# A change to a kernel

A Trainium2 kernel in raw Bass. Each change is traced through the code before it is run; then its result is given, and at the end why.

## The inputs

From the reference program:

~~~python
D_MODEL = 1024
BATCH = 1
SEQ = 512
DEPTH = 1
HGRN_EXPAND = 128
HGRN_WIDTH = D_MODEL
HGRN_HEADS = HGRN_WIDTH // HGRN_EXPAND
HGRN_HEAD_V = HGRN_WIDTH // HGRN_HEADS
HGRN_CHUNK = 16
POOL_WINDOWS = (2, 4, 8, 16)
POOL_GROUPS = len(POOL_WINDOWS)
POOL_WIDTH = D_MODEL
POOL_GROUP_DIM = POOL_WIDTH // POOL_GROUPS
D_FF = 4 * D_MODEL
IN_COLS = 4 * HGRN_WIDTH + POOL_WIDTH + 2 * D_MODEL
DEEPNORM_ALPHA = (2.0 * DEPTH) ** 0.25
DEEPNORM_BETA = (8.0 * DEPTH) ** -0.25
LN_EPS = 1e-5
RMS_EPS = 1e-6
DEPTH_2 = 2
HEAD_DIM = 64
FOX_HEADS = 8
RET_HEADS = 8
FOX_WIDTH = FOX_HEADS * HEAD_DIM
RET_WIDTH = RET_HEADS * HEAD_DIM
EVEN_MIX_WIDTH = FOX_WIDTH + RET_WIDTH
FOX_Q_BLOCK = 128
RET_CHUNK = 128
EVEN_SIZES = (FOX_WIDTH, FOX_WIDTH, FOX_WIDTH, FOX_HEADS, RET_WIDTH, RET_WIDTH, RET_WIDTH, EVEN_MIX_WIDTH)
EVEN_IN = sum(EVEN_SIZES)
EVEN_SPLITS = tuple(int(v) for v in np.cumsum(EVEN_SIZES)[:-1])
NSA_HEADS = 16
NSA_KV_GROUPS = 4
N_BRANCH = 3
CMP_BLOCK = 32
def setup_inputs(seed=0):
    out = dict(first_inputs(seed))
    for name, value in second_inputs(seed + 1).items():
        if name != "x":
            out[name + "_2"] = value
    return out
def setup_inputs(seed=0):
    import zlib
    import numpy as np
    out = dict(_drawn_inputs(seed))
    spreads = {}
    factors = {'lb_logits': 5.079,
     'hgrn_norm_g': 6.294,
     'pool_scale': 3.667,
     'even_b_f_2': 41.875,
     'even_gn_g_2': 2.906,
     'odd_norm_g_2': 3.447,
     'odd_b_gate_2': 7.003,
     'odd_pe_k_2': 8.0,
     'odd_pe_v_2': 3.591}
    for name, (base, spread) in spreads.items():
        noise = np.random.default_rng([zlib.crc32(name.encode()), seed]).standard_normal(out[name].shape)
        drawn = base * np.exp(spread * noise) if base else spread * noise
        out[name] = __import__('jax').numpy.asarray(drawn.astype(out[name].dtype))
    for name, factor in factors.items():
        out[name] = (out[name] * factor).astype(out[name].dtype)
    return out
~~~

## The kernel

This version passes the check below. Parts that the changes do not touch are left out, as marked.

~~~python
from contextlib import ExitStack
import numpy as np
import concourse.bass as bass
from concourse import mybir
F32 = mybir.dt.float32
U32 = mybir.dt.uint32
F16 = mybir.dt.float16
BF16 = mybir.dt.bfloat16
ALU = mybir.AluOpType
ACT = mybir.ActivationFunctionType
AX_X = mybir.AxisListType.X
RMAX = bass.bass_isa.ReduceOp.max
P = 128
SEQ = 512
DM = 1024
TT = SEQ // P
KC = DM // P
SLOTW = 256
# ... lines 19 to 22 left out
LEAST = 2.0 ** -100
HEADS_H = 8
CH = 16
D_FF = 4 * DM
HD = 64
# ... lines 28 to 33 stand in the diff
ALPHA = 2.0 ** 0.25
BIG = 1e30
def bf16_bits(x):
    u = np.ascontiguousarray(x, np.float32).view(np.uint32).astype(np.uint64)
    return ((u + 0x7FFF + ((u >> 16) & 1)) >> 16).astype(np.uint16)
# ... lines 39 to 42 left out
def constants():
    p = np.arange(P)
    c = {}
    c["ident"] = np.eye(P, dtype=np.float32)
    c["ones"] = np.ones((P, P), np.float32)
    c["half_mean"] = np.kron(np.eye(2), np.full((HD, HD), 1.0 / HD)).astype(np.float32)
# ... lines 49 to 70 left out
    tok = (np.arange(TT)[None, :] * P + p[:, None])[:, :, None]
# ... lines 72 to 85 left out
    both = np.stack([up, dn])
# ... lines 87 to 92 left out
    return bass.AP(tensor=x.tensor, offset=x.offset + first, ap=[list(x.ap[0]), [step, TT], [1, width]])
def slopes():
    return [float(np.float32(2.0 ** (-8.0 * (h + 1) / NH))) for h in range(NH)]
def build(nc, a, out):
# ... lines 97 to 99 left out
    with ctx:
# ... lines 101 to 107 left out
        slab = [sb(f"slab{i}", [P, 8, SEQ]) for i in range(6)]
        side = sb("side", [P, 18, SEQ])
        res = side[:, 0:8, :].rearrange("p (t h) n -> p t (h n)", t=TT)
        scr = sb("scr", [P, 6, SEQ])
        ident = sb("ident", [P, P])
# ... lines 113 to 125 left out
        bgate = sb("bgate", [P, 48])
        gates = sb("gates", [P, TT, 48])
# ... lines 128 to 136 left out
        hbias = sb("hbias", [P, 4])
        bank = ctx.enter_context(nc.psum_tensor("bank", [P, 8, SEQ], F32))
        ps = [bank[:, i, :] for i in range(8)]
        SA, SB = ps[0:4], ps[4:8]
        block = ctx.enter_context(nc.Block())
        stream = []
        PAIRED = {"o1", "dn3", "oe", "oo"}
        def cols(w, c0, n=SLOTW):
            return w[:, c0:c0 + n].rearrange("(k p) n -> p k n", p=P)
        def add(key, w, c0, n, tiles=2):
            for i, c in enumerate(range(0, n, SLOTW)):
                m = min(SLOTW, n - c)
                last = 15 if key in PAIRED and i == 2 else tiles * (i + 1)
# ... lines 150 to 162 left out
        MLP = [("up", 0), ("up", 1), ("dn", 0), ("up", 2), ("dn", 1), ("up", 3), ("dn", 2), ("dn", 3)]
# ... lines 164 to 173 left out
        add("qr", W, 1544, 512)
        add("kr", W, 2056, 512)
        add("vr", W, 2568, 512, 4)
        add("ze", W, 3080, 1024)
        add("oe", a["even_w_out_2"][0], 0, 1024, 4)
# ... lines 179 to 191 stand in the diff
        add("oo", a["odd_w_out_2"][0], 0, 1024, 4)
        SPLIT = {"pool", "gb", "f", "q", "v", "og", "ga", "wa", "up0", "up1", "up2", "up3", "dn0", "dn1", "dn2", "dn3", "qf", "kf", "vf", "fl", "qr",
                 "kr", "vr", "ze", "kc", "vc", "ks", "kw", "vs", "vw", "gl", "qo", "zo"}
        split_slots = [i for i, (key, *_) in enumerate(stream) if key in SPLIT]
        NSPLIT = len(split_slots)
# ... lines 197 to 218 left out
        def split_index(key, slot=0):
            return split_slots.index(slot_at(key, slot))
        def undo(key, slot):
            n = split_index(key, slot)
            return winv[:, n:n + 1]
        QSLOTS = {key: at for key, at in (("q", 0), ("qf", 4), ("qo", 6))}
        def undo_q(key, slot):
            c = QSLOTS[key] + slot
# ... lines 227 to 234 left out
        act_chain = sem("act_chain")
        dve_chain = sem("dve_chain")
        S = {}
        mm_done, act_read, dve_read = sem("mm_done"), sem("act_read"), sem("dve_read")
        mlp = [(f"{x}{b}", {"up": 8, "dn": 16}[x]) for x, b in MLP]
        counted = {}
# ... lines 241 to 251 stand in the diff
                               ("kr", 4), ("ze", 8), ("oe", 16), ("gl", 4), ("zo", 8), ("oo", 16)]),
        ):
            n = 0
            for stage, results in stages:
                counted[stage + kind] = (s, n)
                n += results
        def s_(name):
            if name in counted:
                return counted[name][0]
            if name not in S:
                S[name] = sem(name)
            return S[name]
        def n_(name, n):
            return n + (counted[name][1] if name in counted else 0)
        def counter():
            counts = {}
            def own(s):
                counts[s] = counts.get(s, 0) + 1
                return counts[s]
# ... lines 271 to 298 left out
        xhalves = halves(xT[:, :, :])
        ghalves = halves(gateT[:, :, :])
        def hidden(b):
            x = slab[2 * (b % 2)][:, :, :]
            high = slab[4][:, 4 * (b % 2):4 * (b % 2) + 4, :].rearrange("p k n -> p (k n)").bitcast(F16)
            return x, (high.rearrange("p (k n) -> p k n", k=8), halves(x)[0])
        vtok = bytok(vslab)
        prob = slab[0]
        normed = bytok(slab[5])
        pads = side[:, 8:18, :].rearrange("p a n -> p (a n)")
        PADW = SEQ + CH
        vpad = [pads[:, i * PADW:(i + 1) * PADW] for i in (0, 1)]
        wpad = [pads[:, i * PADW:(i + 1) * PADW] for i in (2, 3)]
        frow = [side[0:8, 11 + i, :] for i in range(5)]
        sel = side[:, 16, :].rearrange("p (m n) -> p m n", n=P)
        a2 = [slab[2][:, 0:4, :], slab[2][:, 4:8, :]]
        kdup = [slab[3][:, 0:4, :], slab[3][:, 4:8, :]]
        kcmp = vtok[:, 0, 512:512 + NG * NC]
# ... lines 317 to 323 stand in the diff
        slope_row = side[:, 9, 256:SEQ].bitcast(BF16)
        w2 = [side[:, 10, 128 * i:128 * i + 128].rearrange("p (k n) -> p k n", k=2) for i in (0, 1)]
        petab = [side[:, 10, 256 + 16 * i:272 + 16 * i] for i in (0, 1)]
        def pcmp(h):
            r = h // 8 * 32
            return slab[2][r:r + NC, h % 8, :]
        SLOPE = slopes()
        class Att:
# ... lines 332 to 334 left out
            def q(self, h, t):
                r = h % 2 * HD
                return slab[0][r:r + HD, h // 2, t * P:(t + 1) * P]
# ... lines 338 to 345 left out
            def bias(self, m, e, n):
# ... lines 347 to 352 left out
        FOX, NSA = Att("fox", 8, 1), Att("nsa", NH, 2)
        SCORE_SLOTS, PROB_SLOTS, TURNED_SLOTS = 2, 4, 4
        TURN_LAG, VALUE_LAG = 3, 4
        TPB = ps[4:6]
# ... lines 357 to 359 left out
        def probs(i, e, w):
            slot = 2 * (i % PROB_SLOTS) + e
# ... lines 362 to 370 left out
        def _(sp):
            for t in range(TT):
                sp.dma_start(res[:, t, :], a["x"][0, t * P:(t + 1) * P, :]).then_inc(x_in[t], 16)
                if t == 0:
                    sp.dma_start(ident[:, :], cd["ident"]).then_inc(ident_in, 16)
            for i, (_, src, n, _) in enumerate(stream):
                if i >= NSLOT:
                    key, _, _, results = stream[i - NSLOT]
                    sp.wait_ge(s_(key + "_mm"), n_(key + "_mm", results))
                sp.dma_start(wring[:, i % NSLOT, :, 0:n], src).then_inc(w_in[i % NSLOT], 16)
        @block.gpsimd
        def _(pool):
            def load_gain(name):
                dst, src = gain[name]
# ... lines 385 to 387 left out
            for n in range(NSPLIT):
# ... lines 389 to 401 left out
                if n == split_index("up0", 3):
# ... lines 403 to 407 left out
                    pool.dma_start(slab[3][:, :, :], cd["decay"].rearrange("p (l n) -> p l n", l=8)).then_inc(s_("decay_in"), 16)
                    pool.dma_start(sel, cd["sel"].rearrange("p (l n) -> p l n", l=4)).then_inc(s_("decay_in"), 16)
                if n == split_index("kc"):
                    pool.wait_ge(s_("fox_pv"), len(FOX.steps))
                    load_gain("rms_o")
                    pool.dma_start(side[:, 8, :].bitcast(U32), cd["pick"]).then_inc(s_("nsa_in"), 16)
                    pool.dma_start(side[:, 9, 256:SEQ].bitcast(U32), cd["slope_row"]).then_inc(s_("nsa_in"), 16)
                    pool.dma_start(cdist, cd["cdist"]).then_inc(s_("nsa_in"), 16)
                    pool.dma_start(cmask, cd["cmask"]).then_inc(s_("nsa_in"), 16)
                    for i, x in enumerate("kv"):
                        pool.dma_start(w2[i], a[f"odd_w{x}2_2"][0].rearrange("(k p) n -> p k n", p=P)).then_inc(s_("nsa_in"), 16)
                        for o in range(2):
                            pool.dma_start(petab[i][HD * o:HD * o + HD, :],
                                           a[f"odd_pe_{x}_2"][0].rearrange("(k l) d -> l d k", l=2)[o],
                                           allow_slow_non_contiguous=True).then_inc(s_("nsa_in"), 16)
# ... lines 423 to 430 left out
        NSA_IN = 10 * 16
# ... lines 432 to 435 left out
        def _(pe):
            at = [0]
            def slot(key):
                i = at[0]
                assert stream[i][0] == key, (stream[i][0], key)
                at[0] += 1
                if key in SPLIT:
                    n = split_slots.index(i)
                    pe.wait_ge(s_("w_low"), n + 1)
                    return whigh[:, n % NHIGH, :, :], low_of(i)
                pe.wait_ge(w_in[i % NSLOT], 16 * (i // NSLOT + 1))
                return wring[:, i % NSLOT, :, :]
            def feat_tile(name, w, wcol, src, bank, width=P):
                (wh, wl), (xh, xl) = w, src
                for k in range(KC):
                    pe.matmul(bank, wh[:, k, wcol:wcol + width], xh[:, k, :], start=k == 0, stop=False)
# ... lines 452 to 458 stand in the diff
                        for n in range(4):
                            if chunks[0] > 0 and n == 0:
                                pe.wait_ge(*late)
                            (wh, wl), ww, bank = w[n // 2], slice(n % 2 * P, n % 2 * P + P), banks[n][:, :]
                            for k in chunks:
                                pe.matmul(bank, wh[:, k, ww], xh[:, k, :], start=k == 0, stop=False)
                                pe.matmul(bank, wh[:, k, ww], xl[:, k, :], start=False, stop=False)
                                mm = pe.matmul(bank, wl[:, k, ww], xh[:, k, :], start=False, stop=k == KC - 1)
                            if chunks[0] > 0:
                                mm.then_inc(s_(name + "_mm"), 1)
                    first = 4
                for n in range(first, nm):
                    if n >= 4:
# ... lines 472 to 477 stand in the diff
                for k in range(KC):
                    if name in SPLIT:
                        (wh, wl), (xh, xl) = w, src
                        width = bank.shape[-1]
                        pe.matmul(bank, xh[:, k, tt], wh[:, k, 0:width], start=k == 0, stop=False)
                        pe.matmul(bank, xh[:, k, tt], wl[:, k, 0:width], start=False, stop=False)
                        mm = pe.matmul(bank, xl[:, k, tt], wh[:, k, 0:width], start=False, stop=k == KC - 1)
                    else:
                        mm = pe.matmul(bank, src[:, k, tt], w[:, k, :], start=k == 0, stop=k == KC - 1)
                mm.then_inc(s_(name + "_mm"), 1)
            def tok(name, nslots, src, banks, width=SLOTW, late=None, nlate=1, between=None):
                if late:
                    w = slot(name)
                    for chunks in (range(KC - nlate), range(KC - nlate, KC)):
                        for t in range(TT):
                            if between and chunks[0] == 0 and t == 1:
                                between()
                            if chunks[0] > 0 and t == 0:
                                pe.wait_ge(*late)
                            for k in chunks:
                                mm = pe.matmul(banks[t][:, 0:width], src[:, k, t * P:(t + 1) * P], w[:, k, :],
                                               start=k == 0, stop=k == KC - 1)
                            if chunks[0] > 0:
                                mm.then_inc(s_(name + "_mm"), 1)
                for s in range(1 if late else 0, nslots):
                    w = slot(name)
                    for t in range(TT):
# ... lines 505 to 510 stand in the diff
                    n = 2 * t + h
                    if n >= len(banks):
                        pe.wait_ge(s_(name + "_ev"), n_(name + "_ev", n - 3))
                    for j in range(4):
                        mm = pe.transpose(banks[n % len(banks)][:, j * P:(j + 1) * P],
                                          src[:, t, (4 * h + j) * P:(4 * h + j + 1) * P], ident[:, :])
                    mm.then_inc(s_(name + "_mm"), 1)
            def tok_and_norm(name, src, banks, norm, nsrc, nbanks, lag, key, fbanks, late, nlate=1, between=None):
                tok(name, 2, src, banks, late=late, nlate=nlate, between=between)
                w2, w3 = slot(name), slot(name)
                for t in range(TT):
                    for s, w in enumerate((w2, w3)):
                        n = 8 + 2 * t + s
                        pe.wait_ge(s_(name + "_ev"), n_(name + "_ev", n - 3))
# ... lines 525 to 533 left out
                pe.wait_ge(s_(name + "_ev"), n_(name + "_ev", 16))
                pe.wait_ge(s_(norm + "_ev"), n_(norm + "_ev", 6))
                wh, wl = slot(key)
                xh, xl = xhalves
                for part in (slice(0, 3 * P), slice(3 * P, SEQ)):
                    if part.start > 0:
                        pe.wait_ge(s_(norm + "_y"), TT)
                        turn_tile(norm, nsrc, nbanks, TT - 1)
                        pe.wait_ge(s_(norm + "_ev"), n_(norm + "_ev", 8))
                    for m in range(2):
                        for k in range(KC):
# ... lines 545 to 547 left out
                            mm = pe.matmul(bank, wl[:, k, ww], xh[:, k, part], start=False, stop=k == KC - 1)
                        if part.start > 0:
                            mm.then_inc(s_(key + "_mm"), 1)
            def hgrn_scores(h):
                b = h % 2
                K = [side[:, 9 * b + i, :] for i in range(5)]
                Q = [qT[:, h, :]] + [side[:, 9 * b + 5 + i, :] for i in range(4)]
                for i in range(6):
# ... lines 556 to 564 left out
                    if i < 4:
                        kk, qq = (kT[:, h, :], Q[0]) if i == 0 else (K[i - 1], Q[i - 1])
                        for j in range(TT):
                            mm = pe.matmul(bank[:, j * P:(j + 1) * P], kk[:, j * P:(j + 1) * P],
                                           qq[:, j * P:(j + 1) * P], start=True, stop=True)
                    elif i == 4:
                        pe.matmul(bank[:, 0:P], K[3][:, 0:P], Q[3][:, P:2 * P], start=True, stop=True)
                        pe.matmul(bank[:, P:3 * P], K[4][:, 0:P], Q[4][:, 2 * P:4 * P], start=True, stop=True)
                        mm = pe.matmul(bank[:, 3 * P:4 * P], K[3][:, 2 * P:3 * P], Q[3][:, 3 * P:4 * P],
                                       start=True, stop=True)
                    else:
                        mm = pe.matmul(bank[:, 0:2 * P], K[4][:, P:2 * P], Q[4][:, 2 * P:4 * P], start=True, stop=True)
# ... lines 577 to 591 left out
            def attention(A):
                n, steps, N = A.name, A.steps, len(A.steps)
                for i in range(N + VALUE_LAG):
                    if i < N:
# ... lines 596 to 606 left out
                        for e in range(2):
                            mm = pe.matmul(scores(i, e)[:, 0:w], A.q(2 * m + e, t), A.k(2 * m + e, b, w), start=False, stop=True)
                        mm.then_inc(s_(n + "_sc"), 1)
                    if TURN_LAG <= i < N + TURN_LAG:
                        s = i - TURN_LAG
                        t = steps[s][2]
                        for e in range(2):
# ... lines 614 to 616 left out
                            for j in range(t + 1):
                                mm = pe.transpose(TPB[e][:, j * P:(j + 1) * P], probs(s, e, SEQ)[:, j * P:(j + 1) * P], ident[:, :])
                            mm.then_inc(s_(n + f"_tp{e}"), 1)
                    if i >= VALUE_LAG:
# ... lines 621 to 631 left out
                        for j in range(t + 1):
                            for e in range(2):
                                mm = pe.matmul(ob[e][:, t * P:(t + 1) * P], A.v(2 * m + e, b, j), turned_probs(s, e)[:, j * P:(j + 1) * P],
                                               start=n == "fox" and t == TT - 1 and j == 0, stop=True,
                                               skip_group_check=True)
                        mm.then_inc(s_(n + "_pv"), 1)
            def retention():
                def values(h):
# ... lines 640 to 643 left out
                    for j in range(TT):
                        mm = pe.matmul(SB[m % 2][r:r + HD, j * P:], vtok[:, j, 512 + h * HD:512 + (h + 1) * HD],
                                       pT(h)[:, j, j * P:], start=j == 0, stop=j == TT - 1)
                    mm.then_inc(s_("rt_pv"), 1)
# ... lines 648 to 657 left out
                for h in range(9):
                    if h < 8:
                        m, r = h // 2, h % 2 * HD
                        for j in range(TT):
# ... lines 662 to 664 left out
                            pe.matmul(SA[j][:, j * P:], slab[1][r:r + HD, 4 + m, j * P:(j + 1) * P],
                                      slab[1][r:r + HD, m, j * P:], start=True, stop=True).then_inc(s_("rt_sc"), 1)
                    if h % 2 == 1 and h >= 3:
                        means((h - 3) // 2)
                    if h >= 1:
                        values(h - 1)
                    if h % 2 == 1 and h >= 3:
# ... lines 672 to 704 stand in the diff
                    if g < NG:
                        if g >= 2:
                            pe.wait_ge(s_("cs_ev"), 4 * (g - 1))
                        for hg in range(4):
                            h = 4 * g + hg
                            r = h % 2 * HD
                            for t in range(TT):
                                c = (hg // 2 * TT + t) * NC
                                mm = pe.matmul(SA[2 * (g % 2) + hg % 2][:, c:c + NC], NSA.q(h, t), kcmp[r:r + HD, g * NC:(g + 1) * NC],
                                               start=True, stop=True)
                        mm.then_inc(s_("cs_mm"), 1)
                    if g >= 1:
                        pe.wait_ge(s_("cs_p"), g)
                        for hg in range(4):
# ... lines 719 to 721 left out
                            for t in range(TT):
                                c = (hg * TT + t) * NC
                                mm = pe.transpose(SB[n % 4][0:NC, t * P:(t + 1) * P], csc[(g - 1) % 2][:, c:c + NC], ident[:, :])
                            mm.then_inc(s_("ct_mm"), 1)
# ... lines 726 to 737 left out
            for m in range(8):
# ... lines 739 to 741 left out
                for k in range(2):
                    mm = pe.matmul(SB[m % 4][:, :], w[:, m // 2 * 2 + k, m % 2 * P:(m % 2 + 1) * P],
                                   pooledT[:, m // 2 * 2 + k, :], start=k == 0, stop=k == 1)
                mm.then_inc(s_("wp_mm"), 1)
# ... lines 746 to 778 left out
            for i, (kind, b) in enumerate(MLP):
                banks = (SA, SB)[i % 2]
                if i >= 2:
                    before, bb = MLP[i - 2]
                    pe.wait_ge(s_(f"{before}{bb}_ev"), n_(f"{before}{bb}_ev", 8 if before == "up" else 16))
# ... lines 784 to 800 left out
            feat("kr", 4, xhalves, SA)
            pe.wait_ge(s_("qr_ev"), n_("qr_ev", 4))
            tok("vr", 2, xhalves, SB)
            pe.wait_ge(s_("kr_ev"), n_("kr_ev", 4))
            feat("ze", 8, xhalves, SA)
# ... lines 806 to 808 left out
            pe.wait_ge(s_("decay_in"), 32)
            attention(FOX)
            pe.wait_ge(s_("fox_y"), 4)
            last_variances = retention()
            pe.wait_ge(s_("rt_ea"), 32)
# ... lines 814 to 831 stand in the diff
            pe.wait_ge(s_("zo_ev"), n_("zo_ev", 8))
            compressed_attention()
            pe.wait_ge(s_("ct_ev"), 16)
            pe.wait_ge(s_("ks_ev"), n_("ks_ev", 2))
            pe.wait_ge(s_("kw_ev"), n_("kw_ev", 2))
            attention(NSA)
            pe.wait_ge(s_("nsa_y"), 7)
            tok_and_norm("oo", slab[1], SA, None, None, None, 0, None, None, (s_("nsa_y"), 8))
            assert at[0] == len(stream)
        @block.scalar
        def _(act):
            own = counter()
            def ev(name, n, dst, func=ACT.Copy, bank=None, **kw):
                act.wait_ge(s_(name + "_mm"), n_(name + "_mm", n + 1))
                act.activation(dst, bank, func, **kw).then_inc(s_(name + "_ev"), 1)
                act.wait_ge(s_(name + "_ev"), own(s_(name + "_ev")))
            def root(name, kind, t):
# ... lines 849 to 851 left out
                act.activation(stat[:, t, c:c + 1], stat[:, t, c:c + 1], ACT.Sqrt, bias=eps[:, e:e + 1],
                               scale=sc).then_inc(s_(name + "_r"), 1)
# ... lines 854 to 876 left out
            def turned(name, banks, t):
                c = INPUTS.index(name)
                act.wait_ge(s_("x_scale"), c + 1)
                for h in range(2):
                    n = 2 * t + h
                    act.wait_ge(s_(name + "_mm"), n_(name + "_mm", n + 1))
                    act.activation(xhalves[0][:, 4 * h:4 * h + 4, t * P:(t + 1) * P],
                                   banks[n % len(banks)][:, :].rearrange("p (j n) -> p j n", j=4), ACT.Copy,
                                   scale=xsc[:, c:c + 1]).then_inc(s_("x_high"), 1)
            split_before = set()
            def high(i):
                if i < len(stream) and stream[i][0] in SPLIT and i not in split_before:
                    split_before.add(i)
                    n, m = split_slots.index(i), stream[i][2]
                    if n >= NHIGH:
                        key, _, _, results = stream[split_slots[n - NHIGH]]
                        act.wait_ge(s_(key + "_mm"), n_(key + "_mm", results))
                    act.wait_ge(s_("w_scale"), n + 1)
                    act.activation(whigh[:, n % NHIGH, :, 0:m], wring[:, i % NSLOT, :, 0:m], ACT.Copy,
                                   scale=wsc[:, n:n + 1]).then_inc(s_("w_high"), 1)
            def period(key, slot=0):
                high(slot_at(key, slot) + 1)
# ... lines 899 to 1073 left out
            act.activation(side[HD:HD + 8, 15, :], side[0:8, 15, :], ACT.Copy).then_inc(s_("frow_both"), 1)
            for m in range(8):
# ... lines 1076 to 1080 left out
                act.activation(scr[:, m % 2, :], SA[m % 4][:, :], ACT.Sigmoid, scale=undo("ze", m // 2)).then_inc(s_("ze_sg"), 1)
                act.wait_ge(s_("ze_sg"), own(s_("ze_sg")))
            def attention(A):
                n, steps, N = A.name, A.steps, len(A.steps)
                for i in range(N + TURN_LAG):
                    if i >= TURN_LAG:
# ... lines 1087 to 1090 left out
                        for e in range(2):
                            act.wait_ge(s_(n + f"_tp{e}"), s + 1)
                            act.activation(turned_probs(s, e)[:, 0:w], TPB[e][:, 0:w], ACT.Copy).then_inc(s_(n + f"_te{e}"), 1)
# ... lines 1094 to 1103 left out
            def pair(m):
# ... lines 1105 to 1108 left out
                act.activation(scr[:, 0, :], SB[m % 2][:, :], ACT.Copy).then_inc(s_("rt_oc"), 1)
                act.wait_ge(s_("rt_oc"), own(s_("rt_oc")))
            def pair_stats(m):
# ... lines 1112 to 1119 left out
                act.activation(scr[:, 3, :], SB[3][:, :], ACT.Sqrt, bias=eps[:, 2:3]).then_inc(s_("rt_rs"), 1)
            for h in range(8):
                for j in range(TT):
# ... lines 1123 to 1125 left out
                    act.activation(pT(h)[:, j, j * P:], SA[j][:, j * P:], ACT.Copy).then_inc(s_("rt_ea"), 1)
                    act.wait_ge(s_("rt_ea"), own(s_("rt_ea")))
                if h % 2 == 0 and h >= 2:
                    pair(h // 2 - 1)
                if h % 2 == 1 and h >= 3:
                    pair_stats((h - 3) // 2)
# ... lines 1132 to 1138 stand in the diff
                    bank = (SA, SB)[x][m]
                    for o in range(2):
                        r = slice(o * HD, o * HD + HD)
                        act.activation(a2[x][0:HD, 2 * m + o, :], bank[r, :], ACT.Copy, scale=undo(name, 0)[r, :])
# ... lines 1143 to 1169 stand in the diff
                    for o in range(2):
                        r = slice(o * HD, o * HD + HD)
                        act.activation(kdup[x][0:HD, 2 * m + o, :], (SA, SB)[x][m][r, :], ACT.Copy, scale=undo(name, 0)[r, :])
# ... lines 1173 to 1187 stand in the diff
                act.wait_ge(s_("gate"), own(s_("gate")))
            for m in range(8):
                if m % 2 == 0:
                    period("zo", m // 2)
                act.wait_ge(s_("zo_mm"), n_("zo_mm", m + 1))
                if m >= 2:
                    act.wait_ge(s_("zo_ev"), n_("zo_ev", m - 1))
                act.activation(scr[:, m % 2, :], SA[m % 4][:, :], ACT.Sigmoid, scale=undo("zo", m // 2)).then_inc(s_("zo_sg"), 1)
                act.wait_ge(s_("zo_sg"), own(s_("zo_sg")))
            for g in range(NG + 1):
                if g < NG:
                    act.wait_ge(s_("cs_d"), g + 1)
                    act.activation(csc[g % 2], csc[g % 2], ACT.Exp, scale=-1.0).then_inc(s_("cs_e"), 1)
                    act.wait_ge(s_("cs_e"), own(s_("cs_e")))
                if g >= 1:
                    for hg in range(4):
                        n = 4 * (g - 1) + hg
                        act.wait_ge(s_("ct_mm"), n + 1)
                        act.activation(pcmp(n), SB[n % 4][0:NC, :], ACT.Copy).then_inc(s_("ct_ev"), 1)
# ... lines 1207 to 1210 left out
        def _(dve):
# ... lines 1212 to 1244 left out
            def measure(i):
                if i < len(stream) and stream[i][0] in SPLIT and i not in measured:
# ... lines 1247 to 1255 left out
                    last = scale_of(wexp[:, c], wsc[:, c], winv[:, c], xinv[:, x:x + 1])
# ... lines 1257 to 1269 left out
            def before(key, slot=0):
                low(slot_at(key, slot) + 1)
            def after(key, slot=0):
                measure(slot_at(key, slot) + 2)
# ... lines 1274 to 1475 left out
            def hgrn_levels(h):
                b = h % 2
                K = [side[:, 9 * b + i, :] for i in range(5)]
                Q = [qT[:, h, :]] + [side[:, 9 * b + 5 + i, :] for i in range(4)]
# ... lines 1480 to 1634 left out
            def silu(name, dst):
                for m in range(8):
# ... lines 1637 to 1639 left out
                    dve.scalar_tensor_tensor(dst[:, m, :], SA[m % 4][:, :], undo(name, m // 2), scr[:, m % 2, :], ALU.mult,
                                             ALU.mult).then_inc(s_(name + "_ev"), 1)
# ... lines 1642 to 1644 left out
            def attention(A):
                n, steps, N = A.name, A.steps, len(A.steps)
                per = TT * A.branches
                for i in range(N + VALUE_LAG + 1):
# ... lines 1649 to 1653 left out
                    if 1 <= i < N + 1:
# ... lines 1655 to 1659 left out
                        for e in range(2):
                            pr, h = probs(s, e, (t + 1) * P), 2 * m + e
                            if n == "fox":
                                ins = dve.tensor_scalar(pr, pr, pair_stat(trec, s, e), None, ALU.mult)
                            else:
                                ins = dve.tensor_scalar(pr, pr, pair_stat(trec, s, e), gates[:, t, 3 * h + 1 + b:3 * h + 2 + b],
                                                        ALU.mult, ALU.mult)
                            ins.then_inc(s_(n + "_pn"), 1)
                    if i >= VALUE_LAG + 1 and (i - VALUE_LAG - 1) % per == per - 1:
                        pair_out(A, (i - VALUE_LAG - 1) // per)
            def pair_out(A, m):
# ... lines 1671 to 1673 left out
                dve.tensor_tensor(A.y(m), ob[:, :], slab[5][:, m, :], ALU.mult).then_inc(s_(n + "_y"), 1)
                dve.wait_ge(s_(n + "_y"), own(s_(n + "_y")))
            def retention_out(m):
# ... lines 1677 to 1680 left out
                dve.scalar_tensor_tensor(scr[:, 4, :], scr[:, 1, :], gng[:, m:m + 1], slab[5][:, 4 + m, :], ALU.mult,
                                         ALU.mult).then_inc(dve_chain, 1)
                dve.wait_ge(dve_chain, own(dve_chain))
                dve.tensor_tensor(slab[2][:, 4 + m, :], scr[:, 4, :], scr[:, 3, :], ALU.mult).then_inc(s_("yr"), 1)
# ... lines 1685 to 1688 left out
                    dve.tensor_tensor(pT(h)[:, j, j * P:(j + 1) * P], pT(h)[:, j, j * P:(j + 1) * P], tril[:, :], ALU.mult)\
                        .then_inc(s_("rt_ed"), 1)
                    dve.wait_ge(s_("rt_ed"), own(s_("rt_ed")))
                if h % 2 == 1 and h >= 3:
                    retention_out((h - 3) // 2)
# ... lines 1694 to 1720 stand in the diff
                before("qo", i)
                after("qo", i)
            silu("zo", slab[5])
            dve.wait_ge(s_("gate"), TT)
            for g in range(NG):
                b = g % 2
                x3 = csc[b].rearrange("p (a n) -> p a n", n=NC)
                if g >= 2:
                    dve.wait_ge(s_("ct_mm"), 4 * (g - 1))
                dve.wait_ge(s_("cs_mm"), g + 1)
                for hg in range(4):
                    c = slice(hg * TT * NC, (hg + 1) * TT * NC)
                    dve.scalar_tensor_tensor(csc[b][:, c], cdist, SLOPE[4 * g + hg],
                                             SA[2 * b + hg % 2][:, hg // 2 * TT * NC:(hg // 2 + 1) * TT * NC], ALU.mult, ALU.add)\
# ... lines 1735 to 1740 left out
                dve.tensor_tensor(x3, x3, mn.unsqueeze(2).to_broadcast([P, 16, NC]), ALU.subtract).then_inc(s_("cs_d"), 1)
# ... lines 1742 to 1750 left out
                dve.tensor_tensor(x3, x3, rc.unsqueeze(2).to_broadcast([P, 16, NC]), ALU.mult).then_inc(dve_chain, 1)
                dve.wait_ge(dve_chain, own(dve_chain))
                x4 = csc[b].rearrange("p (h n) -> p h n", h=4)
                dve.tensor_tensor(x4, x4, cmask.unsqueeze(1).to_broadcast([P, 4, TT * NC]), ALU.mult).then_inc(s_("cs_p"), 1)
# ... lines 1755 to 1779 left out
~~~

## The check

Each version is built for the chip and then run in the instruction-level simulator with its race detector on. The run must end, and the outputs must be finite and agree with the reference within bounds. A version can fail by a data race, a semaphore race, a deadlock, NaN or inf, wrong values, a read of memory that it has not written, or a refusal by the build. The simulator fills memory that was never written with NaN and refuses most reads of bytes that still belong to an earlier tile.

## Change 1, to the kernel above

~~~diff
--- before.py
+++ after.py
@@ -28,6 +28,7 @@
 NH = 16
 NG = 4
 NC = 31
+CMP_HIDDEN = 256
 LN_EPS = 1e-5
 RMS_EPS = 1e-6
 GN_EPS = 1e-5
@@ -179,13 +180,17 @@
         W = a["odd_w_in_2"][0]
         add("kc", W, 1024, 256)
         add("vc", W, 1280, 256)
-        for x in "kv":
-            for i in range(2):
-                stream.append(("c" + x, a[f"odd_w{x}1_2"][0][1024 * i:1024 * i + 1024, :].rearrange("(k p) n -> p k n", p=P), SLOTW, i + 1))
+        def first_layer(x, i):
+            rows = a[f"odd_w{x}1_2"][0][1024 * i:1024 * i + 1024, :]
+            stream.append((f"c{x}{i}", rows.rearrange("(k p) n -> p k n", p=P), SLOTW, 1))
         add("ks", W, 1536, 256)
+        first_layer("k", 0)
         add("kw", W, 2048, 256)
+        first_layer("k", 1)
         add("vs", W, 1792, 256, 4)
+        first_layer("v", 0)
         add("vw", W, 2304, 256, 4)
+        first_layer("v", 1)
         add("gl", W, 2560, 48, 4)
         add("qo", W, 0, 1024)
         add("zo", W, 2608, 1024)
@@ -241,11 +246,11 @@
         for s, kind, stages in (
             (mm_done, "_mm", [("tr0", 8), ("pool", 8), ("gb", 8), ("f", 8), ("wp", 8), ("q", 8), ("v", 16), ("wa", 8), ("o1", 16), *mlp, ("qf", 4), ("kf", 4),
                               ("vf", 8), ("fl", 1), ("qr", 4), ("kr", 4), ("vr", 8), ("ze", 8), ("oe", 16),
-                              ("kc", 2), ("vc", 2), ("ck", 2), ("cv", 2), ("cmp", 2), ("ks", 2), ("kw", 2), ("vs", 4),
-                              ("vw", 4), ("gl", 4), ("qo", 8), ("zo", 8), ("oo", 16)]),
+                              ("kc", 2), ("vc", 2), ("ks", 2), ("ck0", 1), ("kw", 2), ("ck1", 1), ("vs", 4), ("cv0", 1),
+                              ("vw", 4), ("cv1", 1), ("gl", 4), ("qo", 8), ("zo", 8), ("oo", 16)]),
             (act_read, "_ev", [("pool", 8), ("gb", 8), ("f", 8), ("v", 16),
                                *[x for x in mlp if x[0][0] == "u"], ("qf", 4), ("kf", 4), ("vf", 8), ("fl", 1),
-                               ("vr", 8), ("kc", 2), ("vc", 2), ("cmp", 2), ("ks", 2), ("kw", 2), ("vs", 4),
+                               ("vr", 8), ("kc", 2), ("vc", 2), ("ks", 2), ("kw", 2), ("vs", 4),
                                ("vw", 4), ("qo", 8)]),
             (dve_read, "_ev", [("tr0", 8), ("wp", 8), ("q", 8), ("wa", 8), ("o1", 16),
                                *[x for x in mlp if x[0][0] == "d"], ("qr", 4),
@@ -317,7 +322,14 @@
         vcmp = [vtok[r:r + NC, 0, 640:896] for r in (0, 32)]
         hid = [vtok[:, 1, 512 + 256 * i:512 + 256 * i + 2 * NG * NC].rearrange("p (m n) -> p m n", m=2) for i in (0, 1)]
         csc = [vtok[:, 2 + i, 512:512 + 16 * NC] for i in (0, 1)]
-        hsig = side[:, 11:13, :].rearrange("p a n -> p (a n)")
+        hsig = [side[0:NG * NC, 11, 256 * i:256 * i + 256] for i in (0, 1)]
+        htok = [side[0:NG * NC, 13, 256 * i:256 * i + 256] for i in (0, 1)]
+        blocks = [slab[1][:, 4 * i:4 * i + 4, :].rearrange("p a n -> p (a n)")[:, 0:16 * NG * NC] for i in (0, 1)]
+        VBANKS = [[SB[2], SB[3], SA[0], SA[1]], SB]
+        def hidden_of(x):
+            return SA[2 + x][0:NG * NC, 0:CMP_HIDDEN]
+        def hidden_turned(x):
+            return SA[2 + x][:, 256:256 + 2 * NG * NC]
         pick = side[:, 8, :].bitcast(BF16).rearrange("p (m n) -> p m n", n=P)
         cdist = side[:, 9, 0:TT * NC]
         cmask = side[:, 9, P:P + TT * NC]
@@ -452,7 +464,7 @@
                     pe.matmul(bank, wh[:, k, wcol:wcol + width], xl[:, k, :], start=False, stop=False)
                     mm = pe.matmul(bank, wl[:, k, wcol:wcol + width], xh[:, k, :], start=False, stop=k == KC - 1)
                 mm.then_inc(s_(name + "_mm"), 1)
-            def feat(name, nm, src, banks, first=0, late=None, nlate=1):
+            def feat(name, nm, src, banks, first=0, late=None, nlate=1, before=None):
                 if late:
                     (xh, xl), w = src, [slot(name), slot(name)]
                     for chunks in (range(KC - nlate), range(KC - nlate, KC)):
@@ -472,6 +484,8 @@
                         pe.wait_ge(s_(name + "_ev"), n_(name + "_ev", n - 3))
                     if n % 2 == 0:
                         w = slot(name)
+                    if before and n in before:
+                        before[n]()
                     feat_tile(name, w, n % 2 * P, src, banks[n % len(banks)][:, :])
             def tok_tile(name, w, t, src, bank):
                 tt = slice(t * P, (t + 1) * P)
@@ -505,6 +519,8 @@
                         n = s * TT + t
                         if n >= 4:
                             pe.wait_ge(s_(name + "_ev"), n_(name + "_ev", n - 3))
+                        if between and not late and n == 2:
+                            between()
                         tok_tile(name, w, t, src, banks[n % 4][:, 0:width])
             def turn_tile(name, src, banks, t):
                 for h in range(2):
@@ -672,33 +688,35 @@
                         variances((h - 3) // 2)
                 means(3)
                 return lambda: variances(3)
-            def compress():
-                pe.wait_ge(s_("nsa_in"), NSA_IN)
-                for x, name in enumerate(("ck", "cv")):
-                    banks = (SA, SB)[x]
-                    pe.wait_ge(s_(("kc_ev", "vc_ev")[x]), n_(("kc_ev", "vc_ev")[x], 2))
-                    for i in range(2):
-                        w = slot(name)
-                        for k in range(KC):
-                            c = KC * i + k
-                            blocks = a2[x][:, :, 2 * c:2 * c + 16 * (NC - 1) + 1:16]
-                            for m in range(2):
-                                wt = w[:, k, m * P:(m + 1) * P]
-                                pe.matmul(banks[m][:, 0:NG * NC].rearrange("p (g n) -> p g n", g=NG), wt, blocks,
-                                          start=c == 0, stop=c == 15)
-                                mm = pe.matmul(banks[2 + m][:, 0:1], wt, petab[x][:, c:c + 1], start=c == 0, stop=c == 15)
-                        mm.then_inc(s_(name + "_mm"), 1)
-                pe.wait_ge(s_("hid_k"), 2)
-                for o in range(2):
-                    for m in range(2):
-                        mm = pe.matmul(SA[2][o * HD:o * HD + HD, 0:NG * NC], w2[0][:, m, :], hid[0][:, m, :],
-                                       start=m == 0, stop=m == 1)
-                mm.then_inc(s_("cmp_mm"), 1)
-                pe.wait_ge(s_("hid_v"), 2)
-                for g in range(NG):
-                    for m in range(2):
-                        mm = pe.matmul(SB[2][0:NC, g * HD:(g + 1) * HD], hid[1][:, m, g * NC:(g + 1) * NC], w2[1][:, m, :],
-                                       start=m == 0, stop=m == 1)
+            def first_layer(x, i):
+                w = slot(("ck", "cv")[x] + str(i))
+                if i == 0:
+                    pe.wait_ge(s_("blocks"), 2 * x + 2)
+                for k in range(KC):
+                    c = KC * i + k
+                    mm = pe.matmul(hidden_of(x), blocks[x][:, c * NG * NC:(c + 1) * NG * NC], w[:, k, :],
+                                   start=c == 0, stop=c == 15)
+                mm.then_inc(s_(f"c{'kv'[x]}{i}_mm"), 1)
+            def turn_hidden(x):
+                pe.wait_ge(s_("hid_tok"), x + 1)
+                for m in range(2):
+                    mm = pe.transpose(hidden_turned(x)[:, m * NG * NC:(m + 1) * NG * NC], htok[x][:, m * P:(m + 1) * P],
+                                      ident[0:NG * NC, 0:NG * NC])
+                mm.then_inc(s_("cmp_t"), 1)
+            def second_layer(x):
+                if x == 0:
+                    pe.wait_ge(s_("nsa_in"), NSA_IN)
+                pe.wait_ge(s_("hid_there"), x + 1)
+                if x == 0:
+                    for o in range(2):
+                        for m in range(2):
+                            mm = pe.matmul(SA[2][o * HD:o * HD + HD, 0:NG * NC], w2[0][:, m, :], hid[0][:, m, :],
+                                           start=m == 0, stop=m == 1)
+                else:
+                    for g in range(NG):
+                        for m in range(2):
+                            mm = pe.matmul(SA[3][0:NC, g * HD:(g + 1) * HD], hid[1][:, m, g * NC:(g + 1) * NC], w2[1][:, m, :],
+                                           start=m == 0, stop=m == 1)
                 mm.then_inc(s_("cmp_mm"), 1)
             def compressed_attention():
                 for g in range(NG + 1):
@@ -814,18 +832,25 @@
             pe.wait_ge(s_("yr"), 2)
             tok_and_norm("oe", slab[2], SA, "rms_o", normed, SB, 1, "kc", SA, (s_("yr"), 4), nlate=2, between=last_variances)
             feat("vc", 2, xhalves, SB)
-            compress()
-            pe.wait_ge(s_("cmp_ev"), n_("cmp_ev", 2))
+            pe.wait_ge(s_("kc_ev"), n_("kc_ev", 2))
             feat("ks", 2, xhalves, SA)
+            first_layer(0, 0)
+            pe.wait_ge(s_("vc_ev"), n_("vc_ev", 2))
             feat("kw", 2, xhalves, SB)
+            first_layer(0, 1)
             pe.wait_ge(s_("ks_ev"), n_("ks_ev", 2))
-            tok("vs", 1, xhalves, SA)
+            tok("vs", 1, xhalves, VBANKS[0], between=lambda: turn_hidden(0))
+            second_layer(0)
+            first_layer(1, 0)
             pe.wait_ge(s_("kw_ev"), n_("kw_ev", 2))
-            tok("vw", 1, xhalves, SB)
             pe.wait_ge(s_("vs_ev"), n_("vs_ev", 4))
-            tok("gl", 1, xhalves, SA, width=48)
+            tok("vw", 1, xhalves, VBANKS[1])
+            first_layer(1, 1)
+            tok("gl", 1, xhalves, [SA[0][:, P * t:P * t + P] for t in range(TT)], width=48)
+            turn_hidden(1)
             pe.wait_ge(s_("vw_ev"), n_("vw_ev", 4))
-            feat("qo", 8, xhalves, SB)
+            feat("qo", 8, xhalves, SB, before={1: lambda: second_layer(1)})
+            pe.wait_ge(s_("cmp_ev"), 2)
             pe.wait_ge(s_("gl_ev"), n_("gl_ev", 4))
             feat("zo", 8, xhalves, SA)
             pe.wait_ge(s_("qo_ev"), n_("qo_ev", 8))
@@ -1132,7 +1157,7 @@
             pair(3)
             pair_stats(3)
             norms(None, "rms_o", SB, "kc", x="oe_x")
-            for x, name in enumerate(("kc", "vc")):
+            def block_rows(x, name):
                 period(name)
                 for m in range(2):
                     act.wait_ge(s_(name + "_mm"), n_(name + "_mm", m + 1))
@@ -1143,27 +1168,7 @@
                         ins = act.activation(a2[x][HD:P, 2 * m + o, 0:SEQ - 1], bank[r, 1:SEQ], ACT.Copy, scale=undo(name, 0)[r, :])
                     ins.then_inc(s_(name + "_ev"), 1)
                     act.wait_ge(s_(name + "_ev"), own(s_(name + "_ev")))
-            for x in range(2):
-                if x == 1:
-                    period("cv", 1)
-                act.wait_ge(s_(("ck_mm", "cv_mm")[x]), n_(("ck_mm", "cv_mm")[x], 2))
-                for m in range(2):
-                    c = 2 * x + m
-                    banks = (SA, SB)[x]
-                    act.activation(hbias[:, c:c + 1], banks[2 + m][:, 0:1], ACT.Copy).then_inc(act_chain, 1)
-                    act.wait_ge(act_chain, own(act_chain))
-                    act.activation(hsig[:, 128 * c:128 * c + NG * NC], banks[m][:, 0:NG * NC], ACT.Sigmoid,
-                                   bias=hbias[:, c:c + 1]).then_inc(s_("hid_sg"), 1)
-                    act.wait_ge(s_("hid_sg"), own(s_("hid_sg")))
-            act.wait_ge(s_("cmp_mm"), n_("cmp_mm", 1))
-            act.activation(kcmp, SA[2][:, 0:NG * NC], ACT.Copy).then_inc(s_("cmp_ev"), 1)
-            act.wait_ge(s_("cmp_ev"), own(s_("cmp_ev")))
-            act.wait_ge(s_("cmp_mm"), n_("cmp_mm", 2))
-            for half in vcmp:
-                ins = act.activation(half, SB[2][0:NC, 0:256], ACT.Copy)
-            ins.then_inc(s_("cmp_ev"), 1)
-            act.wait_ge(s_("cmp_ev"), own(s_("cmp_ev")))
-            for x, name in enumerate(("ks", "kw")):
+            def keys_twice(x, name):
                 period(name)
                 for m in range(2):
                     act.wait_ge(s_(name + "_mm"), n_(name + "_mm", m + 1))
@@ -1173,15 +1178,48 @@
                         ins = act.activation(kdup[x][HD:P, 2 * m + o, :], (SA, SB)[x][m][r, :], ACT.Copy, scale=undo(name, 0)[r, :])
                     ins.then_inc(s_(name + "_ev"), 1)
                     act.wait_ge(s_(name + "_ev"), own(s_(name + "_ev")))
-            for x, name in enumerate(("vs", "vw")):
-                period(name)
-                for t in range(TT):
-                    ev(name, t, vtok[:, t, x * 256:x * 256 + 256], bank=(SA, SB)[x][t][:, 0:256], scale=undo(name, 0))
+            def hidden_sigmoid(x):
+                last = "c" + "kv"[x] + "1_mm"
+                act.wait_ge(s_(last), n_(last, 1))
+                act.activation(hsig[x], hidden_of(x), ACT.Sigmoid).then_inc(s_("hid_sg"), 1)
+                act.wait_ge(s_("hid_sg"), own(s_("hid_sg")))
+            def hidden_copy(x):
+                act.wait_ge(s_("cmp_t"), x + 1)
+                act.activation(hid[x].rearrange("p m n -> p (m n)"), hidden_turned(x), ACT.Copy).then_inc(s_("hid_there"), 1)
+                act.wait_ge(s_("hid_there"), own(s_("hid_there")))
+            block_rows(0, "kc")
+            block_rows(1, "vc")
+            keys_twice(0, "ks")
+            period("ck0")
+            keys_twice(1, "kw")
+            period("ck1")
+            hidden_sigmoid(0)
+            period("vs")
+            for t in range(TT):
+                ev("vs", t, vtok[:, t, 0:256], bank=VBANKS[0][t][:, 0:256], scale=undo("vs", 0))
+                if t == 1:
+                    hidden_copy(0)
+            act.wait_ge(s_("cmp_mm"), 1)
+            act.activation(kcmp, SA[2][:, 0:NG * NC], ACT.Copy).then_inc(s_("cmp_ev"), 1)
+            act.wait_ge(s_("cmp_ev"), own(s_("cmp_ev")))
+            period("cv0")
+            period("vw")
+            for t in range(TT):
+                ev("vw", t, vtok[:, t, 256:512], bank=VBANKS[1][t][:, 0:256], scale=undo("vw", 0))
+            period("cv1")
+            hidden_sigmoid(1)
             period("gl")
+            hidden_copy(1)
             for m in range(8):
                 if m % 2 == 0:
                     period("qo", m // 2)
                 ev("qo", m, slab[0][:, m, :], bank=SB[m % 4][:, :], scale=undo_q("qo", m // 2))
+                if m == 1:
+                    act.wait_ge(s_("cmp_mm"), 2)
+                    for half in vcmp:
+                        ins = act.activation(half, SA[3][0:NC, 0:256], ACT.Copy)
+                    ins.then_inc(s_("cmp_ev"), 1)
+                    act.wait_ge(s_("cmp_ev"), own(s_("cmp_ev")))
             for t in range(TT):
                 act.wait_ge(s_("gl_ev"), n_("gl_ev", t + 1))
                 act.activation(gates[:, t, :], gates[:, t, :], ACT.Sigmoid).then_inc(s_("gate"), 1)
@@ -1694,27 +1732,38 @@
             norm_bound("rms_o")
             retention_out(3)
             add_and_norm("oe", SA, 1.0, None, "rms_o", normed, SB, "kc")
-            for key, slots in (("kc", 1), ("vc", 1), ("ck", 2)):
-                for i in range(slots):
-                    before(key, i)
-                    after(key, i)
-            for x in range(2):
-                before("cv", x)
-                after("cv", x)
+            def add_positions(x, name):
                 for m in range(2):
-                    c = 2 * x + m
-                    dve.wait_ge(s_("hid_sg"), c + 1)
-                    dve.scalar_tensor_tensor(hid[x][:, m, :], (SA, SB)[x][m][:, 0:NG * NC], hbias[:, c:c + 1],
-                                             hsig[:, 128 * c:128 * c + NG * NC], ALU.add, ALU.mult).then_inc(s_(("hid_k", "hid_v")[x]), 1)
-                    dve.wait_ge(s_(("hid_k", "hid_v")[x]), own(s_(("hid_k", "hid_v")[x])))
-            for key, slots in (("ks", 1), ("kw", 1), ("vs", 1), ("vw", 1)):
-                for i in range(slots):
-                    before(key, i)
-                    after(key, i)
+                    g = slice(2 * m, 2 * m + 2)
+                    dve.wait_ge(s_(name + "_ev"), n_(name + "_ev", m + 1))
+                    rows = a2[x][:, g, :]
+                    taken = bass.AP(tensor=rows.tensor, offset=rows.offset, ap=[list(rows.ap[0]), [2, 16], [SEQ, 2], [16, NC]])
+                    pe_of = petab[x]
+                    spread = bass.AP(tensor=pe_of.tensor, offset=pe_of.offset, ap=[list(pe_of.ap[0]), [1, 16], [0, 2], [0, NC]])
+                    made = blocks[x].rearrange("p (c g n) -> p c g n", c=16, g=NG)[:, :, g, :]
+                    dve.tensor_tensor(made, taken, spread, ALU.add).then_inc(s_("blocks"), 1)
+            def hidden_silu(x):
+                dve.wait_ge(s_("hid_sg"), x + 1)
+                dve.tensor_tensor(htok[x], hidden_of(x), hsig[x], ALU.mult).then_inc(s_("hid_tok"), 1)
+            dve.wait_ge(s_("nsa_in"), NSA_IN)
+            before("kc")
+            add_positions(0, "kc")
+            after("kc")
+            before("vc")
+            add_positions(1, "vc")
+            after("vc")
+            for key in ("ks", "ck0", "kw", "ck1"):
+                before(key)
+                after(key)
+            hidden_silu(0)
+            for key in ("vs", "cv0", "vw", "cv1"):
+                before(key)
+                after(key)
+            hidden_silu(1)
             before("gl")
             for t in range(TT):
                 dve.wait_ge(s_("gl_mm"), n_("gl_mm", t + 1))
-                dve.scalar_tensor_tensor(gates[:, t, :], SA[t][:, 0:48], undo("gl", 0), bgate[:, :], ALU.mult, ALU.add).then_inc(s_("gl_ev"), 1)
+                dve.scalar_tensor_tensor(gates[:, t, :], SA[0][:, P * t:P * t + 48], undo("gl", 0), bgate[:, :], ALU.mult, ALU.add).then_inc(s_("gl_ev"), 1)
                 dve.wait_ge(s_("gl_ev"), own(s_("gl_ev")))
             after("gl")
             for i in range(4):
~~~

### Trace

1. Hunks in order.
   - `CMP_HIDDEN = 256` is added.
   - The stream interleaves `ck0, ck1, cv0, cv1` with `ks, kw, vs, vw`.
   - The stage table for `mm_done` is reordered; `cmp` leaves it and the one for `act_read`.
   - New views: `hsig`, `htok` in `side` rows 11 and 13; `blocks` in `slab[1]`; `VBANKS`; `hidden_of` and `hidden_turned` in SA[2] and SA[3].
   - `feat` gains `before`; `tok` calls `between` at n == 2.
   - PE: `compress` becomes `first_layer`, `turn_hidden`, `second_layer`, with semaphores `blocks`, `hid_tok`, `cmp_t`, `hid_there`, `cmp_mm`.
   - PE calls: `vs` takes SB[2], SB[3], SA[0], SA[1]; `gl` takes four column slices of SA[0].
   - ACT: evictions are reordered, with `hidden_sigmoid` and `hidden_copy`.
   - DVE: `add_positions`, `hidden_silu`, and the `gl` read moved to `SA[0][:, P * t:P * t + 48]`.

2. Stream and counts. PE takes slots as kc, vc, ks, ck0, kw, ck1, vs, cv0, vw, cv1, gl, qo, zo, which is the append order, so `assert stream[i][0] == key` holds. The `_mm` table has the same order with 2, 2, 2, 1, 2, 1, 4, 1, 4, 1, 4, 8. `first_layer` increments once per half, matching its 1 result. The ACT `_ev` order is kc, vc, ks, kw, vs, vw, qo, matching its table. `cmp_mm` and `cmp_ev` now get their own semaphores, and their waits use plain 1 and 2. Counts agree.

3. Weight pipeline. Could a half or its low part be missed? `before(key)` is low of slot + 1 and `after` is measure of slot + 2. `before("vc")` lows ks, `before("ck0")` kw, `before("ck1")` vs, `before("cv0")` vw, `before("cv1")` gl, `before("gl")` qo. ACT's `period` calls on vc, ck0, ck1, cv0 and cv1 make the high parts of ks, kw, vs, vw and gl; the non-split slots skip. Each high part is requested before the eviction that depends on it. NHIGH and the body of `low` are left out; nothing printed forms a cycle.

4. `blocks`. Size 16·124 = 1984 of 2048 elements per half of `slab[1]`. `taken` starts at row 4x+2m and reaches 30 + 16·30 = 510 in a row, plus 512 for the second group. ACT writes columns 0..510 on partitions 64..127 and all 512 below, so every byte read was written; `dve.wait_ge(s_(name + "_ev"), ... m + 1)` orders it. `spread` has three free dims with steps 1, 0, 0. Its 16 positions per half-partition match the `petab` load, and `NSA_IN` is awaited. PE waits `blocks` ≥ 2, then ≥ 4. Position added before the product equals the old bias by linearity.

5. Old readers of `slab[1]`: retention scores are among them. DVE reaches `add_positions` only after `add_and_norm("oe")`, and `kc_ev` implies PE has completed kc, later in PE order than retention. The Trainium skill states that matmuls complete in program order, so those reads are over.

6. Hidden for x = 0. PE accumulates SA[2][0:124, 0:256] over c = 0..15, start only at c = 0; kw in between goes to SB[0] and SB[1], so no other start hits SA[2]. ACT sigmoid waits `ck1_mm`; DVE waits `hid_sg` 1 and writes `htok[0]`, all of [124, 256]. PE transposes after `hid_tok` 1 into columns 256..503, 124 each, with a 124×124 identity. ACT copies after `cmp_t` 1. PE's `second_layer(0)` rewrites columns 0..123 of SA[2] only after `hid_there` 1. ACT copies `kcmp` after `cmp_mm` 1. Each engine's turn on that bank is separated by a semaphore.

7. Deadlock around vs? PE: vs t = 0, t = 1, `turn_hidden(0)`, t = 2, 3, `second_layer(0)`. ACT: sigmoid, vs evictions 0 and 1, `hidden_copy(0)`, evictions 2 and 3, then `cmp_mm`. DVE's silu comes before its vs work and needs only the sigmoid. The chain runs forward.

8. vs and vw banks. vs t = 0, 1 use SB[2], SB[3]; kw only had SB[0], SB[1]. vs t = 2, 3 use SA[0], SA[1], released by `ks_ev` 2. vw takes all of SB after `kw_ev` 2 and `vs_ev` 4. Closed.

9. Hidden for x = 1 uses SA[3]. `turn_hidden(1)` follows gl, ACT copies, `second_layer(1)` runs before qo tile 1 after `hid_there` 2, and ACT reads SA[3][0:31, 0:256] after qo eviction 1 with `cmp_mm` 2. zo reaches SA only after `cmp_ev` 2 and `gl_ev` 4. Ordered.

10. gl. PE runs `tok("gl", 1, xhalves, [SA[0][:, P * t:P * t + P] ...], width=48)`: t = 0 writes columns 0..47, t = 1 columns 128..175, t = 2 256..303, t = 3 384..431, all in bank SA[0], all four quadrants. In `tok` a wait comes only for `n >= 4`; nslots is 1, so n is 0..3 and PE never waits between tiles. Each tile is 24 matmuls and ends with one `gl_mm` increment.
    DVE waits `gl_mm` t + 1 and reads `SA[0][:, P * t:P * t + 48]`. After tile 0, DVE may read columns 0..47 while PE is already issuing tile 1 into the same bank. Is anything ordering that read with tile 1? `gl_ev` is awaited by PE only before zo, at 4. Nothing earlier closes it. Middle trip: the read of 128..175 against tile 2's writes. Last trip: after `gl_mm` 4, PE goes on to SA[3], so that read alone is free.
    The addresses are disjoint, so the values would be right. But the Trainium skill says a TensorE write and a VectorE read in one bank and quadrant at once collide even at disjoint columns, and that PSUM must be guarded by bank and quadrant. Before the change each t had its own bank `SA[t]`.

11. Could DVE always be late enough? Before gl it runs `hidden_silu(1)`, which waits ACT's sigmoid of SA[3] after cv1, and `before("gl")`. That delays the first read possibly, but no semaphore makes it follow tile 3, so the accesses remain unordered.

12. Forecast. Stream, counts, layouts and hidden hand-offs close. The one open place is gl: PE's writes of tiles 1 to 3 and DVE's reads of tiles 0 to 2 share bank SA[0] without an order. The expected failure is a PSUM bank conflict reported as a data race; the remaining doubt is whether the detector counts disjoint columns.

Verdict before the run: it fails with a data race (chance of passing: 27 in 100).

### Result

The version failed with a data race.

~~~text
PsumBankConflict: PSUM bank conflict (core 0): DVE READ(bank) and the earlier PE WRITE(bank) both use PSUM bank 0, partitions 0-31, and nothing orders them: the earlier instruction is PE instruction #6638 and engine DVE is only synchronized with PE instructions through #6566.
Prior Instruction I-7800 :  PE Matmult out=[dt.float32@bank_set+384:[[4096, 128], [1, 48]]] in=[dt.float16@whigh_set+1792:[[6144, 128], [1, 48]], dt.float16@xT_set+8064:[[8192, 128], [1, 128]]] start_tensor_calc=False stop_tensor_calc=True tile_size=(128, 128) tile_position=(0, 0)  update:S[mm_done]++1
Current Instruction I-15383 : DVE TensorScalarPtr wait:S[mm_done]>=262 out=[dt.float32@gates_set:[[192, 128], [1, 48]]] in=[dt.float32@bank_set:[[4096, 128], [1, 48]], dt.float32@winv_set+87:[[96, 128], [1, 1]], dt.float32@bgate_set:[[48, 128], [1, 48]]] op0=AluOpType.mult reverse0=False op1=AluOpType.add reverse1=False apply_transpose=False is_tensor_scalar_addr=False is_scalar_tensor_tensor=True is_tensor_tensor_scan=False negate_second_output=False  update:S[dve_read]++1
~~~

## Trying a fix

Step 10 found this fault. DVE's wait for 262 on `mm_done` covers PE only through #6566; the unordered write is #6638, exactly 72 matmuls (three tiles) later, at `bank_set+384`, tile 3's columns. Every DVE read of bank 0 must follow all four `gl` tiles.

~~~diff
--- before.py
+++ after.py
@@ -1762,6 +1762,6 @@
             hidden_silu(1)
             before("gl")
+            dve.wait_ge(s_("gl_mm"), n_("gl_mm", TT))
             for t in range(TT):
-                dve.wait_ge(s_("gl_mm"), n_("gl_mm", t + 1))
                 dve.scalar_tensor_tensor(gates[:, t, :], SA[0][:, P * t:P * t + 48], undo("gl", 0), bgate[:, :], ALU.mult, ALU.add).then_inc(s_("gl_ev"), 1)
                 dve.wait_ge(s_("gl_ev"), own(s_("gl_ev")))
~~~

The wait for `gl_mm` at TT puts all four reads of SA[0] behind the last `gl` matmul, and PE writes that bank again only in `zo`, after `gl_ev` 4. PE's `gl` tiles wait for no `gl_ev`, so no cycle arises, and no count changes. The hand-offs through SA[2] and SA[3] look closed; what remains is a second fault hidden behind this one, in left-out lines or in the later `qo` and `cmp` steps. Chance of passing: 85 in 100.

The patched version passed the check.

The run confirms the wait for all four tiles; the patched version was not run on a chip. The patch cures the fault and keeps the shared bank. It gives up any overlap of the `gates` reads with later `gl` tiles. "Must follow all four" is too strong: PE waiting for each read would also do. "Again only in `zo`" is false: `compressed_attention` and `oo` write SA[0] later too.

## Why change 1 failed

The deciding rule is in the message and in the Trainium skill's PSUM page: a TensorE write and a VectorE read in one bank and quadrant collide even at disjoint columns, with an error and mostly wrong reads. A chip whose accesses overlapped would be harmed. Before the change each tile had its own bank, `SA[t]`, and that protected the same per-tile wait.

The trace in hindsight. The forecast was right, by the right cause. Step 10 decided it, and step 11 rightly held that DVE's lateness orders nothing. The message pairs tile 0's read with tile 3's last matmul, a pair that step 12 includes; step 10 names only the next tile for each read.

The list of counts in step 2 leaves out the 8 of `zo`, which changes nothing in its conclusion.

Step 3 rested on the left-out body of `low` and on NHIGH; the patched version keeps that stream order and those calls, so its pass settles the doubt for the simulator. Step 12's doubt whether the detector counts disjoint columns is settled: it does. The hidden-layer hand-offs of steps 6, 7 and 9 stand unchanged in the patched version. The trace named no second fault, and the run showed none.

To carry over. When a change packs results that had a PSUM bank each into column slices of one bank, check that every per-tile reader waits for the last matmul into that bank, or that the writer waits for the reader; disjoint columns do not separate two engines.
